# A change to a kernel

A Trainium2 kernel in raw Bass. Each change is traced through the code before it is run; then its result is given, and at the end why.

## The inputs

From the reference program:

~~~python
D_MODEL = 1024
BATCH = 1
SEQ = 256
DEPTH = 2
GRID_W = 64
CTX_LEN = 256
N_MIXERS = 3
N_MOD = 9
D_FF = 2816
MACARON_W = 0.5
NORM_EPS = 1e-6
NEG_INF = -1e9
DA_HEADS = 8
DA_HEAD_DIM = 64
DA_Q_BLOCK = 128
ROPE_BASE = 10000.0
ROPE_PAIRS = DA_HEAD_DIM // 4
NA_HEADS = 16
NA_HEAD_DIM = D_MODEL // NA_HEADS
NA_ROWS = 8
NA_COLS = 16
RW_HEAD = 64
RW_HEADS = D_MODEL // RW_HEAD
RW_DECAY_LORA = 64
RW_AAA_LORA = 64
RW_GATE_LORA = 160
RW_LN_EPS = 64e-5
RMS_EPS = 1e-6
Q_BLOCK = 128
MLA_HEADS = 4
MLA_NOPE = 64
MLA_ROPE = 32
MLA_V = 64
MLA_Q_LORA = 256
MLA_KV_LORA = 128
MLA_WIDTH = MLA_HEADS * MLA_V
ROPE_THETA = 10000.0
GDN_HEADS = 4
GDN_DK = 128
GDN_DV = 128
GDN_CONV = 4
GDN_CHUNK = 64
GDN_WIDTH = GDN_HEADS * GDN_DV
MOBA_HEADS = 4
MOBA_DH = 64
MOBA_BLOCK = 256
MOBA_TOPK = 3
MOBA_WIDTH = MOBA_HEADS * MOBA_DH
T5_BUCKETS = 32
T5_MAX_DIST = 2048
MIX_WIDTH = MLA_WIDTH + GDN_WIDTH + MOBA_WIDTH
IN_COLS = sum(IN_SIZES)
_drawn_inputs = setup_inputs
def setup_inputs(seed=0):
    out = dict(first_inputs(seed))
    for name, value in second_inputs(seed + 1).items():
        if name != "x":
            out[name + "_2"] = value
    return out
def setup_inputs(seed=0):
    import zlib
    import numpy as np
    out = dict(_drawn_inputs(seed))
    spreads = {}
    factors = {'da_subln_g': 3.15,
     'na_rpb': 5.884,
     'norm_w_2': 6.126,
     'mla_q_norm_2': 8.0,
     'mla_kv_norm_2': 8.0,
     'gdn_norm_w_2': 8.0,
     't5_table_2': 3.663,
     'final_norm_w_2': 2.808}
    for name, (base, spread) in spreads.items():
        noise = np.random.default_rng([zlib.crc32(name.encode()), seed]).standard_normal(out[name].shape)
        drawn = base * np.exp(spread * noise) if base else spread * noise
        out[name] = __import__('jax').numpy.asarray(drawn.astype(out[name].dtype))
    for name, factor in factors.items():
        out[name] = (out[name] * factor).astype(out[name].dtype)
    return out
~~~

## The kernel

This version passes the check below. Parts that the changes do not touch are left out, as marked.

~~~python
from contextlib import ExitStack, contextmanager
import numpy as np
import concourse.bass as bass
from concourse import mybir
F32 = mybir.dt.float32
F32R = mybir.dt.float32r
ALU = mybir.AluOpType
ACT = mybir.ActivationFunctionType
AX = mybir.AxisListType
P = 128
D = 1024
DC = D // P
CTX, SEQ = 256, 256
# ... lines 14 to 20 left out
SLOT = DC * 256
# ... lines 22 to 113 left out
    def up(self, k=1):
        self.n += k
        return self.now()
# ... lines 117 to 122 left out
    def take(self):
        bank = self.first + self.n % self.count
        free = self.n // self.count
        if self.turn is not None:
            free = self.turn + free
        return bank, self.up(), free
# ... lines 129 to 131 left out
        before = [t.n for t, _ in tallies]
# ... lines 133 to 144 left out
def build(nc, A, out, const, tab_dram, rows_dram):
    with ExitStack() as ctx:
        def sb(name, shape):
            return ctx.enter_context(nc.sbuf_tensor(name, shape, F32))
        def sem(name):
            return ctx.enter_context(nc.semaphore(name))
        banks = ctx.enter_context(nc.psum_tensor("banks", [P, 8, 512], F32))
        psum = [banks[:, b, :] for b in range(8)]
        hT = sb("hT", [P, DC, T])
        with nc.sbuf_tensor("scratch", [P, 2 * DC * T], F32) as scratch:
            pass
        uR = ctx.enter_context(nc.sbuf_tensor("uR", [P, 2, DC, T], F32R))
        with nc.sbuf_tensor("gR", [P, 2, F0, T], F32R) as gR:
# ... lines 158 to 161 left out
        wh = ctx.enter_context(nc.sbuf_tensor("wh", [P, 2, SLOT], F32R))
        wl = ctx.enter_context(nc.sbuf_tensor("wl", [P, 2, SLOT], F32R))
# ... lines 164 to 172 left out
        half = sb("half", [P, 2, T])
        rootR = ctx.enter_context(nc.sbuf_tensor("rootR", [P, 2, 2 * TT], F32R))
        identR = ctx.enter_context(nc.sbuf_tensor("identR", [P, P], F32R))
        with nc.sbuf_tensor("ada_buf", [P, 768 + DC * ADA_N], F32) as ada_buf:
# ... lines 177 to 182 left out
        negm = sb("negm", [P, 2, 2, 2])
# ... lines 184 to 278 left out
        w_hi = sem("w_hi")
        w_lo = sem("w_lo")
# ... lines 281 to 289 left out
        w_half = sem("w_half")
# ... lines 291 to 322 left out
        sc_full = sem("sc_full")
# ... lines 324 to 332 left out
        negm_ready = sem("negm_ready")
# ... lines 334 to 427 left out
        def steps(text):
            words = [word.split("@") for word in text.split()]
            return [((a.split(".")[0], *map(int, a.split(".")[1:])), [int(b) for b in "".join(rest)]) for a, *rest in words]
        HY_PE_BANKS = steps("""
# ... lines 432 to 435 left out
            L.3.0@3 Mq.1@6 L.2.1@4 W.15.0 Mr.1@3 P.3.0@25 P.2.1@64 W.15.1 L.4.0@3 W.13.0 L.3.1@2 P.4.0@54 As.0@6
            As.1@7 As.2@3 P.3.1@24 L.5.0@5 At.0@6 As.3@7 L.4.1@5 At.1@2 P.5.0@46 P.4.1@35 At.2@7 Av.0@2 L.6.0@4
            Av.1@6 Av.2@7 At.3@2 P.6.0@4 L.5.1@3 Av.3@5 W.13.1 P.5.1@76 W.12.0 L.6.1@2 F.1@4 W.12.1 F.2@3 F.3@5
            As.4@6 P.6.1@7 W.10.0 F.4@2 As.5@4 F.5@3 As.6@5 At.4@7 F.6@6 Av.4@2 As.7@3 At.5@4 At.6@7 Fs@5 Av.5@2
            W.10.1 Av.6@6 At.7@4 Fd.0@5 Fd.1@3 O.0.0 Av.7@2 O.0.1 O.0.2 O.0.3 O.1.0 O.1.1 O.2.0 O.2.1 O.3.0
            O.3.1""")
        HY_PE = [tok for tok, _ in HY_PE_BANKS]
        HY_ACT = [tok for tok, _ in steps("""
            Ld.0 We.5 Ld.1 We.7 S.5 Ld.2 We.6 S.7 We.14 Ld.3 S.6 Ld.4 We.4 Ld.5 We.3 S.4 Ld.6 We.0 S.3 We.11 Ld.7 Gt Ge
            We.1 Ld.8 T.4.0 De.1 De.0 Eg We.9 Ld.9 Mv.1 Mk.0 TY.0 Mv.0 Mk.1 L.1.0 We.8 Ld.10 TY.1 Mq.0 L.2.0 S.8
            We.2 Ld.11 L.1.1 T.8.0 T.8.1 L.3.0 Mq.1 L.2.1 We.15 Ld.12 L.4.0 L.3.1 As.0 As.1 L.5.0 At.0 As.2 L.4.1
            As.3 At.1 At.2 L.6.0 At.3 L.5.1 We.13 Ld.13 L.6.1 F.1 We.12 Ld.14 F.2 F.3 As.4 F.5 As.5 At.4 As.6 F.6
            At.5 As.7 At.6 U.0 We.10 U.2 At.7 U.4 U.6 Ld.15 Ld.16 Sq.0 Ld.17 Sq.1 Ld.18 Sq.2 Sq.3
            Ld.19""")]
        HY_DVE = [tok for tok, _ in steps("""
            Re.0 C.5 Re.1 C.7 Re.2 C.6 Re.3 St.1 Re.4 Di.1.1 C.4 Re.5 C.3 Di.1.0 Re.6 Sc.1.0 Sc.1.1 St.0 Ga Re.7
            Di.0.0 Gb Di.0.1 Sc.0.0 Cu Cb.1 Cb.0 Ms Re.8 Md.1 Md.0 KK.0 Me.1 Sc.0.1 TL.0 Xa.0 Re.9 Lm.1.0 Xt.0 QK.0
# ... lines 453 to 459 stand in the diff
            return l * len(same) + same.index(tok) + 1
        def last(l, order, *toks):
            return max(count(l, order, *tok) for tok in toks)
        def hy_products():
            plan, uses, full = {}, [0] * 8, dict.fromkeys("wg", 0)
            def take(key, kind, taken, counted=1):
                full[kind] += counted
                plan[key] = (taken, [uses[b] for b in taken], full[kind])
                for b in taken:
                    uses[b] += 1
            for l in range(LAYERS):
                for tok, taken in HY_PE_BANKS:
                    if tok[0] == "W":
                        b = HY_BLOCKS.index(tok[1])
# ... lines 474 to 478 left out
                    elif tok[0] == "O":
                        if tok[1] == 0 and tok[2] == 0:
                            for j in range(2):
                                take((l, "O", 0, j), "w", [j], j)
                        elif tok[1] == 3:
                            take((l, *tok), "w", [(6, 3)[tok[2]]])
                        elif tok[1] and tok[2] == 0:
                            take((l, "O", tok[1]), "w", [1 + tok[1]])
# ... lines 487 to 491 left out
        HY_DIAGS = [tok for tok in HY_DVE if tok[0] in ("Di", "Md", "Fd")]
        HY_STATS = [tok for tok in HY_DVE if tok[0] in ("St", "Ms", "Fs")]
        def hy_diag(tok):
            a = {"Di": lambda g, p: (8 * g + 4 * p, 4), "Md": lambda p: (16 + 2 * p, 2), "Fd": lambda p: (24 + 4 * p, 4)}[tok[0]](*tok[1:])
            return (*a, diags[HY_DIAGS.index(tok) % 2])
        HALF_W = STAT_W // 2
        TAIL = (FC - F0) * P
        STAGES = ["ffn00", "da", "ffn01", "ffn10", "na", "ffn11", "hy0", "hy1"]
        run = STAGES
        ADA_STAGES = ("ffn00", "ffn01")
        FILLS = {"ffn00": 2, "da": 1, "ffn01": 2, "ffn10": 2, "na": 1}
# ... lines 503 to 520 left out
        def da_products():
            plan, uses, full, turn = {}, [0] * 8, 0, 0
            def take(key, bank=None, counted=1):
                nonlocal full, turn
                full += counted
                if bank is None:
                    bank = turn % 2
                    turn += 1
                plan[key] = (bank, uses[bank], full)
                uses[bank] += 1
            for n in range(-8, -5):
                take(("unit", n), 6 if n == -6 else n + 10)
            for n in DA_STEPS:
                g, i = da_unit(n)
                if i is not None and n >= -5:
                    take(("unit", n), n + 10 if n < -4 else None)
# ... lines 537 to 542 left out
                if n in DA_TURNS:
                    take(("turn", n), None, 0)
                if n == DA_PIECE:
                    take(("ada", n), None, 0)
# ... lines 547 to 553 stand in the diff
            for m in range(-8, 24):
                bank = 6 if m == -6 else m + 10 if m < -4 else turn % 2
                turn += m >= -4
                full += 1
                plan["unit", m] = (bank, uses[bank], full)
# ... lines 559 to 566 left out
        SC0, TR0 = 32, 32
# ... lines 568 to 589 left out
        def _(sp):
# ... lines 591 to 598 left out
            def block_in(s, pairs):
                b = nblk.now()
                if not isinstance(b, int) or b >= 2:
                    sp.wait_ge(w_lo, b - 1)
# ... lines 603 to 724 left out
        def _(pe):
# ... lines 726 to 799 left out
            def head_together(os, u0):
                w = weights(0, DC, 256)
                late = [x[:, 1, 0:DC * 256].rearrange("p (k n) -> p k n", k=DC) for x in (wh, wl)]
                def unit(k, j):
                    return product_step(os[j], both(late if j == 2 else w, k, slice(j % 2 * P, j % 2 * P + P)),
                                        both(u2, k, slice(0, T)), k == 0, k == DC - 1)
                for k in range(DC):
# ... lines 807 to 815 left out
                    if k == 3:
                        head_mul(3)
                        pe.wait_ge(w_half, tl["half"].up())
# ... lines 819 to 840 left out
            def postnorm(st, c0):
# ... lines 842 to 868 left out
                to, n = run[run.index(st) + 1], FILLS.get(st, 0)
# ... lines 870 to 894 left out
            def weights(s, kc, width):
                pe.wait_ge(w_lo, tl["w"].up())
                return [w[:, s, 0:kc * width].rearrange("p (k n) -> p k n", k=kc) for w in (wh, wl)]
            def by_halves():
                pe.wait_ge(w_half, tl["half"].up())
                return [x[:, 0, :].rearrange("p (k n) -> p k n", k=DC) for x in (wh, wl)], (w_lo, tl["w"].up())
            def first_weights():
                w = weights(0, DC, 256)
                pe.wait_ge(w_half, tl["half"].up())
                return [w, [x[:, 1, 0:DC * 256].rearrange("p (k n) -> p k n", k=DC) for x in (wh, wl)]]
# ... lines 905 to 923 left out
            def da_heads():
# ... lines 925 to 934 left out
                os = [ga("unit", n) for n in range(-8, -5)]
                for ins in together(os, ws, lambda k: both(u2, k), [u0 + 2 * (k + 1) for k in range(DC)]):
                    ins.then_inc(ga_full, 1)
                w = weights(1, DC, 256)
                pe.wait_ge(ada_rows, tl["ada"].n)
                pe.wait_ge(ada_added, tl["ada"].n - 1)
                for n in DA_STEPS:
                    g, i = da_unit(n)
                    if i is not None:
                        if n >= -5 and i in (0, 2, 4):
                            w = weights((3 * g + i // 2) % 2, DC, 256)
                        if n >= -5:
                            o = ga("unit", n)
# ... lines 948 to 957 left out
                    if 0 <= m < len(items):
# ... lines 959 to 963 left out
                        for j in range(2):
                            ins = mm(banks[:, 2 + m % 2 * 2 + j, 0:nk], it["q"][j], it["k"][j], start=True, stop=True)
                        ins.then_inc(sc_full, 1)
# ... lines 967 to 1005 left out
                    if n == OUT_STEP:
                        for j in range(2):
                            pe.wait_ge(ga_free[j], GA_USES[j])
                        w = weights(0, DC, 256)
# ... lines 1010 to 1025 left out
            def na_heads():
# ... lines 1027 to 1030 left out
                def unit_bank(m):
                    slot, before, _ = NG["unit", m]
# ... lines 1033 to 1035 left out
                ws = first_weights()
# ... lines 1037 to 1040 left out
                w = weights(1, DC, 256)
                pe.wait_ge(ada_rows, tl["ada"].n)
                pe.wait_ge(ada_added, tl["ada"].n - 1)
                for m in NA_STEPS:
# ... lines 1045 to 1050 left out
                    if i is not None and m >= -5:
                        if m == -4:
                            w, all_in = by_halves()
                        elif i in (0, 2, 4):
                            w = weights((3 * g + i // 2) % 2, DC, 256)
# ... lines 1056 to 1065 left out
                    if j == 0 and 0 <= n - 1 < NA_N:
# ... lines 1067 to 1078 left out
                    if j == 0 and 0 <= n + 2 < NA_N:
                        b, it = n % 2, items[n + 2]
                        pe.wait_ge(qkv_ready, qkv0 + (n + 2) // 4 * 4 + 3 + it["pair"] % 2)
                        pe.wait_ge(sc_free[b], SC0 // 2 + (n + 2) // 2)
                        pe.wait_ge(bias_ready, n + 3)
                        for h in range(2):
                            mm(banks[:, 2 + 2 * b + h, :], it["q"][h], it["k"][h], start=True, stop=False)
                        for h in range(2):
                            ins = mm(banks[:, 2 + 2 * b + h, CTX:T], flip, maskb[:, h, :], start=False, stop=True)
                        ins.then_inc(sc_full, 1)
                    if 0 <= n < NA_N:
# ... lines 1090 to 1093 left out
                            ins = nc.tensor.transpose(psum[6][:, kt * P:kt * P + P], prob[:, n % 2, j, kt * P:kt * P + P], ident)
                        ins.then_inc(tr_full, 1)
                    if m == NA_OUT:
                        for b in range(2):
# ... lines 1098 to 1105 stand in the diff
                                               both(u2, k, slice(CTX, T)), k == 0, k == DC - 1)
                            if k == DC - 1:
                                ins.then_inc(gemm_full, 1)
                tl["qkv"].up(16)
                tl["v"].up(16)
                tl["probn"].up(NA_N)
                tl["probT"].up(2 * NA_N)
            def hybrid(l):
# ... lines 1114 to 1121 left out
                def take(*key):
                    taken, uses, _ = HP[(l, *key)]
                    for b, n in zip(taken, uses):
                        if n:
                            pe.wait_ge(hb_free[b], n)
                    return psum[taken[0]]
# ... lines 1128 to 1137 left out
                for tok in HY_PE:
                    kind, *at_ = tok
                    if kind == "W":
                        n, j = at_
                        b = HY_BLOCKS.index(n)
# ... lines 1143 to 1149 stand in the diff
                                return product_step(psum[c_][:, 0:SEQ], both(w[late if c_ == 2 else n], k, slice(c_ % 2 * P, c_ % 2 * P + P)),
# ... lines 1151 to 1158 stand in the diff
                            continue
                        all_in = None
                        if j == 0 and b == 2:
                            w[n], all_in = by_halves()
                            w["o"] = take("W", n)
                        elif j == 0:
                            w[n] = weights(b % 2, DC, width)
                            w["o"] = take("W", n)
                        elif b == 1:
                            weights(1, DC, width)
# ... lines 1169 to 1187 left out
                    elif kind == "St":
# ... lines 1189 to 1191 left out
                        for c_ in range(4):
                            for t in range(2):
                                src = qsq[:, c_, t * P:t * P + P] if g == 0 else hsq[:, 4 + c_, t * P:t * P + P]
                                ins = mm(o[:, 2 * c_ + t:2 * c_ + t + 1], src, ones[:, 0:1], start=True, stop=True)
                        ins.then_inc(hg_full, 1)
                    elif kind in ("Di", "Fd"):
                        _, _, d = hy_diag(tok)
                        pe.wait_ge(hd_ready, l * len(HY_DIAGS) + HY_DIAGS.index(tok) + 1)
# ... lines 1200 to 1277 left out
                    elif kind == "Fs":
# ... lines 1279 to 1285 left out
                    elif kind == "Ms":
                        pe.wait_ge(we_done, last(l, HY_ACT, ("We", 0), ("We", 1)))
                        o = take(*tok)
                        for t in range(2):
                            for k in range(2):
                                mm(o[:, t:t + 1], half[:, 0, k * SEQ + t * P:k * SEQ + t * P + P], ones[:, 0:1],
                                   start=(k == 0), stop=(k == 1))
                        for t in range(2):
                            ins = mm(o[:, 2 + t:3 + t], half[:, 1, t * P:t * P + P], ones[:, 0:1], start=True, stop=True)
                        ins.then_inc(hg_full, 1)
                    elif kind == "Md":
                        _, _, d = hy_diag(tok)
                        pe.wait_ge(hd_ready, l * len(HY_DIAGS) + HY_DIAGS.index(tok) + 1)
# ... lines 1299 to 1339 left out
                    elif kind == "As":
# ... lines 1341 to 1359 left out
                    elif kind == "At":
                        i = at_[0]
                        nt = items[i]["tile"] + 1
                        pe.wait_ge(hprob_ready, count(l, HY_DVE, "At", i))
# ... lines 1364 to 1368 left out
                    elif kind == "Av":
# ... lines 1370 to 1375 left out
                        pe.wait_ge(hprobT_ready, count(l, HY_ACT, "At", i))
# ... lines 1377 to 1382 left out
                    elif kind == "O":
                        b, j = at_
                        cols = slice(j * P, j * P + P)
                        if b == 0:
                            if j == 0:
                                w["out"] = weights(0, DC, 256)
                                w["two"] = [take("O", 0, c_) for c_ in range(2)]
                            pe.wait_ge(u_ready, u0 + DC + count(0, HY_DVE, "V", 2 * j))
                            for k in (2 * j, 2 * j + 1):
                                for c_ in range(2):
                                    ins = product_step(w["two"][c_][:, 0:SEQ], both(w["out"], k, slice(c_ * P, c_ * P + P)),
                                                       both(u2, k, slice(CTX, T)), k == 0, k == DC - 1)
# ... lines 1395 to 1401 stand in the diff
                        if b == 3:
                            w["o"] = take(*tok)
                        a = j * SEQ if b < 3 else 0
# ... lines 1405 to 1432 left out
            for st in run:
                c0, streams = shape_of(st)
                if st.startswith("ffn"):
                    u0 = tl["u"].n
                    tl["u"].up(DC * len(streams))
                    def gates(first, carries, halves=False):
                        for s in range(2):
                            if s and (carries or first and st != run[0]):
                                ada_turn()
                            if first and s == 0:
# ... lines 1443 to 1445 left out
                                else:
                                    made = together(os, first_weights(), lambda k: both(u2, k, slice(c0, T)),
                                                    [u0 + len(streams) * (k + 1) for k in range(DC)])
# ... lines 1449 to 1454 left out
                            else:
                                w = weights(s, DC, 2 * P)
# ... lines 1457 to 1482 left out
                elif st in ("da", "na"):
# ... lines 1484 to 1487 left out
                    for b in range(1, 4):
                        w = weights(b % 2, DC, 256)
# ... lines 1490 to 1514 left out
        def _(act):
            gemm, small = Banks(0, 4), Banks(4, 2)
            own = Tally()
            tl = {k: Tally() for k in ("h", "var", "n", "g", "gm", "sq", "negm", "probn", "pv", "o", "vh", "aa", "head",
                                       "yadd", "w0", "w1", "split", "ada", "p")}
            def do(ins, *signals):
                ins.then_inc(act_step, 1)
                act.wait_ge(act_step, own.up())
                for s in signals:
                    act.sem_inc(s, 1)
# ... lines 1525 to 1539 left out
            def fill_bank(to):
                return psum[0] if to in ("da", "na") else psum[6]
# ... lines 1542 to 1552 left out
            def scaled(l, sub, k, streams, src=None, *free):
                for s in streams:
                    a = slice(s * CTX, s * CTX + SEQ)
                    e = slice((s - streams[0]) * CTX, (s - streams[0]) * CTX + SEQ)
                    do(A_(yT[:, k, a], yT[:, k, a] if src is None else src[:, e], ACT.Copy,
                          scale=coefG[:, 3 * l + sub, k, s:s + 1]), *([*free, gy_ready] if s == streams[-1] else []))
            def scaled_and_squares(st, l, sub, k, streams, c0, src=None, *free):
                scaled(l, sub, k, streams, src, *free)
                do(A_(triple(st, k)[:, 1, c0:T], yT[:, k, c0:T], ACT.Square), sq2_ready)
            def last_scaled(l, sub, streams):
                act.wait_ge(p_ready, tl["p"].up())
                scaled(l, sub, DC - 1, streams)
# ... lines 1565 to 1608 left out
            def da_heads():
# ... lines 1610 to 1613 left out
                for n in DA_STEPS:
                    g, i = da_unit(n)
                    m = n + 1
                    if 0 <= m < len(items):
                        b, nk = m % 2, items[m]["nk"]
                        act.wait_ge(negm_ready, negm0 + m + 1)
# ... lines 1620 to 1647 left out
                    if n == DA_LEAD:
                        act.wait_ge(ga_full, GA["unit", 23][2])
# ... lines 1650 to 1659 left out
            def na_heads():
                negm0, probn0, pv0 = tl["negm"].n, tl["probn"].n, tl["pv"].n
                for m in NA_STEPS:
                    g, i = da_unit(m)
                    n, j = divmod(m, 2)
                    if j == 0 and 0 <= n + 1 < NA_N:
                        b = (n + 1) % 2
                        act.wait_ge(negm_ready, negm0 + n + 2)
# ... lines 1668 to 1692 left out
                    if m == NA_LEAD[0]:
                        act.wait_ge(ga_full, NG["unit", 23][2])
# ... lines 1695 to 1704 left out
            def hybrid(l):
# ... lines 1706 to 1716 left out
                for tok in HY_ACT:
# ... lines 1718 to 1822 left out
                    elif kind == "As":
                        i = at_[0]
                        b, nk = i % 2, items[i]["nk"]
                        act.wait_ge(peak_ready, count(l, HY_DVE, "As", i))
                        if i >= 2:
                            act.wait_ge(hg_full, HP[l, "At", i - 2][2])
# ... lines 1829 to 1850 left out
                    elif kind == "U":
                        k = at_[0]
                        act.wait_ge(hw_full, HP[l, "W", HY_BLOCKS[-1]][2])
                        if k == 0:
                            act.wait_ge(y_taken, last(l, HY_DVE, *[("Y", i) for i in range(4)]))
                        elif k == 6:
                            act.wait_ge(y_taken, last(l, HY_DVE, *[("Y", i) for i in range(4, 8)]))
                        else:
                            act.wait_ge(y_scaled, count(l, HY_DVE, "Fc", k // 2 - 1))
# ... lines 1860 to 1899 left out
            for st in run:
                c0, streams = shape_of(st)
# ... lines 1902 to 1911 left out
                if st.startswith("ffn"):
# ... lines 1913 to 1962 left out
                    for k in range(DC):
# ... lines 1964 to 1972 left out
                        if c0:
# ... lines 1974 to 1976 left out
                            elif k == DC - 1:
                                lead_front(SLOT // 2, SLOT, w_hi)
                        elif k == DC - 3:
                            lead_tail()
                        elif k == DC - 2:
                            lead_front(0, SLOT // 2, n0_half)
                            lead_front(SLOT // 2, TAIL, w_hi)
                        if k == DC - 1:
                            lead_columns()
                    last_scaled(l, sub, streams)
                    if FILLS.get(st) == 2:
                        ada_out(fill_bank(run[run.index(st) + 1]))
                elif st in ("da", "na"):
# ... lines 1990 to 1993 left out
                    for k in range(DC):
# ... lines 1995 to 2003 left out
                        else:
                            scaled_and_squares(st, l, sub, k, streams, c0, o, free)
                    last_scaled(l, sub, streams)
# ... lines 2007 to 2013 left out
        def _(pool):
# ... lines 2015 to 2020 left out
            for st in run:
                c0, streams = shape_of(st)
# ... lines 2023 to 2029 left out
                if st == "hy1":
                    root(2, 6)
                for tok in HY_STATS if st.startswith("hy") else ():
# ... lines 2033 to 2036 left out
                    elif tok[0] == "Fs":
# ... lines 2038 to 2042 left out
        def _(dve):
            gemm, small = Banks(0, 4), Banks(4, 2)
            own = Tally()
            tl = {k: Tally() for k in ("root", "wide", "silu", "exp", "pv", "aa", "sq", "sq2", "copy", "gy", "split", "uh", "gh", "ada", "half", "sums",
                                       "tail", "cols")}
            V = nc.vector
            def do(ins, *signals):
                ins.then_inc(vec_step, 1)
                dve.wait_ge(vec_step, own.up())
                for s in signals:
                    dve.sem_inc(s, 1)
# ... lines 2054 to 2098 left out
            def norm(to, c0, streams, k, rs):
                if to in SUB:
                    V.tensor_tensor(yT[:, k, c0:T], hT[:, k, c0:T], rs[:, 0:T - c0], ALU.mult).then_inc(n_ready, 1)
                else:
                    scale = vec[:, 0, V_NW + int(to[2]) * DC + k:V_NW + int(to[2]) * DC + k + 1]
                    stt(yT[:, k, CTX:T], hT[:, k, CTX:T], scale, rs[:, CTX - c0:T - c0]).then_inc(n_ready, 1)
            def low(to, streams, k):
                a = slice(CTX * streams[0], T)
                if k == 1 and FILLS.get(run[run.index(to) - 1]) == 2:
                    dve.wait_ge(ada_full, tl["ada"].n + 2)
                dve.wait_ge(uh_ready, tl["uh"].up())
                V.tensor_tensor(uR[:, 1, k, a], yT[:, k, a], uR[:, 0, k, a].bitcast(F32),
                                ALU.subtract).then_inc(u_ready, len(streams))
            def head_norm(to):
                rs, free = product(small)
                b = tl["split"].n + 1
# ... lines 2115 to 2127 left out
                low(to, [0, 1], 0)
                plain(6)
                low(to, [0, 1], 1)
                plain(7)
                low(to, [0, 1], 2)
                low(to, [0, 1], 3)
                dve.wait_ge(w_hi, tl["split"].up())
                rest_columns(b, 0, w_half)
                rest_columns(b, 1, w_lo)
                for n in range(2):
                    ada_add()
                coef_in(0, 0, slice(4, DC))
                dve.sem_inc(n_ready, 4)
# ... lines 2141 to 2153 stand in the diff
                do(V.tensor_tensor(wl[:, s, 0:n], wraw[:, s, 0:n], wh[:, s, 0:n].bitcast(F32), ALU.subtract), w_lo)
            def rest_next():
                b = tl["split"].n
                if b < len(SIZES):
                    rest(b % 2, SIZES[b])
            def rest_columns(b, j, *signals, ks=slice(0, DC)):
                def half_of(x):
                    return x[:, b % 2, :].rearrange("p (k n) -> p k n", k=DC)[:, ks, j * P:j * P + P]
                do(V.tensor_tensor(half_of(wl), half_of(wraw), half_of(wh).bitcast(F32), ALU.subtract), *signals)
            def rest_halves():
                b = tl["split"].n
                dve.wait_ge(n0_half, tl["half"].up())
                rest_flat(b, 0, SLOT // 2, w_half)
                dve.wait_ge(w_hi, tl["split"].up())
                rest_flat(b, SLOT // 2, SLOT, w_lo)
            def rest_flat(b, a, e, *signals):
                s = b % 2
                do(V.tensor_tensor(wl[:, s, a:e], wraw[:, s, a:e], wh[:, s, a:e].bitcast(F32), ALU.subtract), *signals)
            def residual(st, c0, streams, chunk, to):
# ... lines 2173 to 2182 left out
                for k in range(DC - 1):
# ... lines 2184 to 2188 left out
                    elif k == DC - 3:
                        b = tl["split"].n
                        dve.wait_ge(w_hi, tl["split"].up())
# ... lines 2192 to 2197 left out
                    if feed and c0 and k == DC - 2:
                        b = tl["split"].n
                    elif feed and k == DC - 3:
                        b = tl["split"].n
# ... lines 2202 to 2206 left out
                elif feed:
                    dve.wait_ge(n0_half, tl["half"].up())
                    rest_flat(b, 0, SLOT // 2)
                else:
                    rest_flat(b, SLOT // 2, SLOT, w_lo)
# ... lines 2212 to 2214 left out
                if feed and c0:
                    dve.wait_ge(n0_half, tl["half"].up())
                    rest_flat(b, 0, SLOT // 4)
                elif feed:
                    dve.wait_ge(w_hi, tl["split"].up())
                    rest_flat(b, SLOT // 2, TAIL, w_lo)
# ... lines 2221 to 2231 left out
                else:
                    dve.wait_ge(n1_half, tl["cols"].up())
                    rest_columns(b + 1, 0, ks=slice(0, DC // 2))
# ... lines 2235 to 2242 left out
                if feed and c0:
                    dve.wait_ge(w_hi, tl["split"].up())
                    rest_flat(b, SLOT // 2, SLOT, w_lo)
                else:
                    rest_columns(b + 1, 0, w_half, ks=slice(DC // 2, DC))
# ... lines 2248 to 2264 left out
                if feed and c0:
                    dve.wait_ge(n1_half, tl["cols"].up())
                    rest_columns(b, 0, w_half)
                rs, free2 = product(small)
                for k in range(DC):
                    dve.wait_ge(vec_step, added[k])
                    norm(to, c0, streams, k, rs)
                    if k:
                        low(to, streams, k - 1)
# ... lines 2274 to 2277 left out
                low(to, streams, DC - 1)
                dve.sem_inc(free, 1)
                dve.sem_inc(free2, 1)
                if FILLS.get(st) == 2:
                    ada_add(psum[1] if to in ("da", "na") else psum[7])
                dve.wait_ge(w_hi, tl["split"].up())
                rest_columns(b, 1, w_lo)
# ... lines 2285 to 2289 left out
            def da_heads():
                items = list(da_items())
                exp0, pv0 = tl["exp"].n, tl["pv"].n
                for n in DA_STEPS:
                    g, i = da_unit(n)
                    m = n + 1
                    if 0 <= m < len(items):
                        b, nk = m % 2, items[m]["nk"]
                        dve.wait_ge(sc_full, m + 1)
                        do(V.reduce_max(negm[:, b, 1, :], banks[:, 2 + 2 * b:4 + 2 * b, 0:nk], AX.X, negate=True), negm_ready)
# ... lines 2300 to 2323 left out
                    if i is not None:
                        if i >= 4:
                            slot, _, full = GA["unit", n]
# ... lines 2327 to 2329 left out
                        if j is not None:
# ... lines 2331 to 2333 left out
                            do(V.tensor_tensor(half[:, 0, 0:SEQ], psum[slot][:, 0:SEQ], c("sin"), ALU.mult), ga_free[slot])
                            do(V.tensor_tensor(x, x, c("cos"), ALU.mult))
                            do(V.tensor_tensor(x, x, half[:, 0, 0:SEQ], ALU.add), rope_ready)
# ... lines 2337 to 2355 left out
            def na_heads():
                items = list(na_items())
                exp0, pv0 = tl["exp"].n, tl["pv"].n
                def tables(n):
                    p, t = items[n]["pair"], items[n]["tile"]
                    if n:
                        dve.wait_ge(sc_full, SC0 + n)
# ... lines 2363 to 2368 left out
                                  ap=[raw.ap[0], [T if t and 2 * p >= HH else SPAN, 2], [RPB_C, ROWS], [1, GRID_W]])
                    def over(name):
                        a = c(name)
                        return bass.AP(tensor=a.tensor, offset=a.offset, ap=[a.ap[0], [0, 2], [0, ROWS], [1, GRID_W]])
# ... lines 2373 to 2385 stand in the diff
                        do(V.reciprocal(rsum[:, b, 1, :], rsum[:, b, 0, :]))
                        for h in range(2):
                            x = prob[:, b, h, :]
                            do(V.tensor_scalar(x, x, rsum[:, b, 1, h:h + 1], None, ALU.mult), *([probn_ready] if h else []))
                    if m - 1 > -7 and split_unit(*da_unit(m - 1)):
                        rest_next()
                    p, r = divmod(m - 5, 4)
                    if r == 0 and 0 <= p < 8:
                        dve.wait_ge(pv_done, pv0 + 2 * p + 2)
# ... lines 2395 to 2400 stand in the diff
                    if i is not None:
                        if i >= 4:
                            slot, _, full = NG["unit", m]
                            dve.wait_ge(ga_full, full)
# ... lines 2405 to 2410 left out
                    if m == NA_REST[0]:
                        dve.wait_ge(n0_half, tl["half"].up())
                        rest_flat(tl["split"].n, 0, SLOT // 2)
                    elif m == NA_REST[1]:
                        b = tl["split"].n
                        dve.wait_ge(w_hi, tl["split"].up())
                        rest_flat(b, SLOT // 2, SLOT, w_lo)
                tl["exp"].up(NA_N)
                tl["pv"].up(NA_N)
                obank[0] += 8
            def hybrid(l):
                if l:
# ... lines 2423 to 2431 stand in the diff
                items = list(hy_items())
                root0 = tl["root"].n
                tl["root"].up(len(HY_STATS))
# ... lines 2435 to 2452 left out
                for tok in HY_DVE:
                    kind, *at_ = tok
                    if kind == "Re":
# ... lines 2456 to 2477 left out
                    elif kind in ("Di", "Fd", "Md"):
                        a, nt, d = hy_diag(tok)
                        of = {"Di": ("St", *at_[0:1]), "Fd": ("Fs",), "Md": ("Ms",)}[kind]
                        n = HY_DIAGS.index(tok)
                        if n >= 2:
                            dve.wait_ge(hg_full, HP[(l, *HY_DIAGS[n - 2])][2])
                        dve.wait_ge(root_ready, root0 + HY_STATS.index(of) + 1)
# ... lines 2485 to 2571 left out
                    elif kind == "Fs":
                        o, free = product(hg_full, *tok)
                        statistics(o, free, [(24, 32, 0, 1.0 / P, EPS)])
                    elif kind == "Fz":
# ... lines 2576 to 2579 left out
                    elif kind == "Fc":
                        p = at_[0]
                        o, free = product(hg_full, "Fd", p)
# ... lines 2583 to 2600 left out
                    elif kind == "Mr":
# ... lines 2602 to 2604 left out
                        tmp = two(half[0:MLA_QK, 0, :])
# ... lines 2606 to 2608 left out
                    elif kind == "Mp":
                        o, free = product(hg_full, *tok)
                        do(V.tensor_tensor(half[64:96, 0, 0:SEQ], o[64:96, 0:SEQ], c("sin96")[64:96, :], ALU.mult), free)
                        do(V.tensor_tensor(half[64:96, 1, 0:SEQ], mk[64:96, 0, :], c("cos96")[64:96, :], ALU.mult))
                        do(V.tensor_tensor(mk[64:96, :, :], rep(half[64:96, 0, 0:SEQ], 4), rep(half[64:96, 1, 0:SEQ], 4),
                                           ALU.add), mp_ready)
                    elif kind == "As":
# ... lines 2616 to 2618 left out
                        do(V.reduce_max(negm[:, b, 1, :], two(o)[:, :, 0:nk], AX.X, negate=True), peak_ready)
                    elif kind == "At":
                        i = at_[0]
                        b, nk = i % 2, items[i]["nk"]
                        dve.wait_ge(hexp_ready, count(l, HY_ACT, "As", i))
# ... lines 2624 to 2627 left out
                    elif kind == "Y":
                        i = at_[0]
                        k, t = i // 2, items[i]["tile"]
                        o, free = product(hg_full, "Av", i)
# ... lines 2632 to 2637 stand in the diff
                        V.tensor_tensor(uR[:, 1, k:k + 2, CTX:T], yc[:, k:k + 2, :],
                                        uR[:, 0, k:k + 2, CTX:T].bitcast(F32), ALU.subtract).then_inc(u_ready, 1)
                    elif kind == "Ss":
# ... lines 2641 to 2646 left out
                    elif kind == "Oe":
# ... lines 2648 to 2653 left out
                        if b == 3:
                            for j in range(2):
                                k = 2 * b + j
                                o, free = product(hw_full, "O", b, j)
                                do(V.tensor_tensor(hT[:, k, CTX:T], hT[:, k, CTX:T], o[:, 0:SEQ], ALU.add), free, h_ready)
                                weighted(k)
                        elif b == 0:
                            dve.wait_ge(hw_full, HP[l, "O", 0, 1][2])
                            do(V.tensor_tensor(x, x, banks[:, 0:2, 0:SEQ], ALU.add), hb_free[0], hb_free[1], h_ready, h_ready)
                        else:
                            o, free = product(hw_full, "O", b)
# ... lines 2665 to 2692 left out
            for j in range(2):
                do(V.tensor_tensor_reduce(half[:, 0, 0:64], lamv[:, 128 * j:128 * j + 64],
# ... lines 2695 to 2698 left out
            for st in run:
                c0, streams = shape_of(st)
                to = run[run.index(st) + 1] if st != run[-1] else None
                if st == run[0]:
                    head_norm(st)
                if st.startswith("ffn"):
# ... lines 2705 to 2707 left out
                    for part, kc in enumerate((F0, FC - F0)):
                        ada = [(tl["ada"], 1)] if st in ADA_STAGES else []
                        alone = [c0 > 0 and part == 0, c0 > 0]
                        def gate_pair(i, first, last):
                            for s in range(2):
# ... lines 2713 to 2715 left out
                                do(V.tensor_tensor(half[:, s, 0:w], half[:, s, 0:w], o[:, 0:w], ALU.mult),
# ... lines 2717 to 2723 left out
                                do(V.tensor_tensor(gR[:, 1, k:k + 1, c0:T], half[:, s:s + 1, 0:w],
# ... lines 2725 to 2729 left out
                        with repeat(dve, kc // 2 - sum(alone), (gemm, 4), (own, 6 + len(ada)), (tl["silu"], 2), (tl["gh"], 2),
                                    (tl["split"], 2), *ada) as i:
                            for s in range(2):
# ... lines 2733 to 2737 left out
                                do(V.tensor_tensor(half[:, s, 0:w], half[:, s, 0:w], o[:, 0:w], ALU.mult),
# ... lines 2739 to 2742 left out
                                do(V.tensor_tensor(gR[:, 1, k, c0:T], half[:, s:s + 1, 0:w],
# ... lines 2744 to 2772 left out
                    residual(st, c0, streams, add, to)
                elif st in ("da", "na"):
# ... lines 2775 to 2790 left out
                    residual(st, c0, streams, copied, to)
# ... lines 2792 to 2820 left out
~~~

## The check

Each version is built for the chip and then run in the instruction-level simulator with its race detector on. The run must end, and the outputs must be finite and agree with the reference within bounds. A version can fail by a data race, a semaphore race, a deadlock, NaN or inf, wrong values, a read of memory that it has not written, or a refusal by the build. The simulator fills memory that was never written with NaN and refuses most reads of bytes that still belong to an earlier tile.

## Change 1, to the kernel above

~~~diff
--- before.py
+++ after.py
@@ -453,7 +453,7 @@
             Lm.2.0 KK.1 QK.1 Me.0 Mp TL.1 Xa.1 P.1.0 C.8 Lm.1.1 Lm.3.0 Xt.1 P.2.0 Lm.2.1 Re.10 P.1.1 Lm.4.0 Re.11
             Lm.3.1 Dv Mr.1 P.3.0 P.2.1 Mr.0 Lm.5.0 Re.12 Lm.4.1 P.4.0 As.0 As.1 Dq At.0 P.3.1 At.1 As.2 As.3 Lm.5.1
             Lm.6.0 At.2 P.5.0 At.3 Y.0 P.4.1 Y.2 Y.1 P.6.0 Lm.6.1 Y.3 P.5.1 Re.13 Re.14 P.6.1 As.4 F.4 At.4 As.5
-            As.6 At.5 Y.4 At.6 Fz As.7 Fs Y.5 At.7 Fd.0 Fd.1 Y.6 V.0 Fc.0 Fc.1 V.2 Y.7 V.4 V.6 Re.15 Oe.0 Re.16 Oe.1
+            As.6 At.5 Y.4 At.6 Fz As.7 Fs Y.5 At.7 Fd.0 Fd.1 Y.6 V.0 Fc.0 Fc.1 V.2 Y.7 V.4 V.6 Rc Oe.0 Re.16 Oe.1
             Re.17 Ss.1 Oe.2 Re.18 Ss.2 Oe.3""")]
         def count(l, order, *tok):
             same = [x for x in order if x[0] == tok[0]]
@@ -547,7 +547,9 @@
             return plan, uses
         GA, GA_USES = da_products()
         NA_STEPS = range(-8, 36)
-        NA_OUT = 28
+        NA_OUT = 26
+        NA_KS = [26, 27, 28, 29, 30, 31, 33, 35]
+        NA_EARLY = 24
         NA_N = 16
         def na_products():
             plan, uses, full, turn = {}, list(GA_USES), GA["spread", 7][2], 0
@@ -1098,8 +1100,8 @@
                             pe.wait_ge(ga_free[b], NG_USES[b])
                         w = weights(0, DC, 256)
                         os = [gbank() for c_ in range(2)]
-                    k = m - NA_OUT
-                    if 0 <= k < DC:
+                    if m in NA_KS:
+                        k = NA_KS.index(m)
                         pe.wait_ge(on_ready, tl["on"].up())
                         for c_ in range(2):
                             ins = product_step(os[c_][:, 0:SEQ], both(w, k, slice(c_ * P, c_ * P + P)),
@@ -1143,7 +1145,10 @@
                         width = HY[n][1]
                         if b == 0:
                             late = HY_BLOCKS[1]
-                            w[n], w[late] = first_weights()
+                            w[n] = weights(0, DC, 256)
+                            if l == 0:
+                                pe.wait_ge(w_half, tl["half"].up())
+                            w[late] = [x[:, 1, 0:DC * 256].rearrange("p (k n) -> p k n", k=DC) for x in (wh, wl)]
                             take("W", n)
                             w["o"] = take("W", late)
                             def unit(k, c_):
@@ -1151,8 +1156,12 @@
                                                     both(u2, k, slice(CTX, T)), k == 0, k == DC - 1)
                             for k in range(DC):
                                 pe.wait_ge(u_ready, u0 + k + 1)
-                                for c_ in range(3 if k < DC // 2 else 2):
+                                for c_ in range(3 if k < DC // 2 and (l == 0 or k == DC // 2 - 1) else 2):
                                     ins = unit(k, c_)
+                                if l and k == DC // 2 - 2:
+                                    pe.wait_ge(w_half, tl["half"].up())
+                                    for e in range(k + 1):
+                                        unit(e, 2)
                             ins.then_inc(hw_full, 1)
                             for k in range(DC // 2, DC):
                                 unit(k, 2)
@@ -1395,7 +1404,12 @@
                             if j == 3:
                                 ins.then_inc(hw_full, 1)
                             continue
-                        if j == 0:
+                        if b == 1:
+                            pe.wait_ge(*((w_lo, tl["w"].up()) if j else (w_half, tl["half"].up())))
+                            w["out"] = [x[:, 1, :].rearrange("p (k n) -> p k n", k=DC) for x in (wh, wl)]
+                            if j == 0:
+                                w["o"] = take("O", 1)
+                        elif j == 0:
                             w["out"] = weights(b % 2, DC, 256)
                             if b < 3:
                                 w["o"] = take("O", b)
@@ -2141,13 +2155,16 @@
                 for k in range(4, DC):
                     low(to, [0, 1], k)
                 dve.sem_inc(free, 1)
-            def first_norm(to, c0, streams):
+            def first_norm(to, c0, streams, b):
                 rs, free = product(small)
                 for k in range(DC + 1):
                     if k < DC:
                         norm(to, c0, streams, k, rs)
                     if k:
                         low(to, streams, k - 1)
+                    if k == 2:
+                        dve.wait_ge(w_hi, tl["split"].up())
+                        rest_columns(b, 0, w_half)
                 dve.sem_inc(free, 1)
             def rest(s, n=SLOT):
                 dve.wait_ge(w_hi, tl["split"].up())
@@ -2373,13 +2390,15 @@
                     x = maskb[:, :, :].rearrange("p h (r n) -> p h r n", r=ROWS)
                     do(V.tensor_tensor(x, raw, over("win"), ALU.mult))
                     do(V.tensor_tensor(x, x, over("notwin"), ALU.add), bias_ready)
+                def peak(n):
+                    b = n % 2
+                    dve.wait_ge(sc_full, SC0 + n + 1)
+                    do(V.reduce_max(negm[:, b, 1, :], banks[:, 2 + 2 * b:4 + 2 * b, :], AX.X, negate=True), negm_ready)
                 for m in NA_STEPS:
                     g, i = da_unit(m)
                     n, j = divmod(m, 2)
-                    if j == 0 and 0 <= n + 1 < NA_N:
-                        b = (n + 1) % 2
-                        dve.wait_ge(sc_full, SC0 + n + 2)
-                        do(V.reduce_max(negm[:, b, 1, :], banks[:, 2 + 2 * b:4 + 2 * b, :], AX.X, negate=True), negm_ready)
+                    if m < NA_EARLY and j == 0 and 0 <= n + 1 < NA_N:
+                        peak(n + 1)
                     if j == 0 and 0 <= n < NA_N:
                         b = n % 2
                         dve.wait_ge(exp_ready, exp0 + n + 1)
@@ -2395,6 +2414,8 @@
                         do(V.tensor_copy(bigc[:, p, CTX:T], psum[7][:, 0:SEQ]), o_taken, head_ready)
                     if j == 1 and 0 <= n + 3 < NA_N:
                         tables(n + 3)
+                    if m > NA_EARLY and j == 1 and 0 <= n + 2 < NA_N:
+                        peak(n + 2)
                     if m == NA_TURN:
                         slot = NG["turn", m][0]
                         ada_add(psum[slot], ga_free[slot])
@@ -2423,9 +2444,7 @@
                     pair_variance()
                     own_parts(CTX)
                     b = tl["split"].n
-                    dve.wait_ge(w_hi, tl["split"].up())
-                    rest_columns(b, 0, w_half)
-                    first_norm("hy1", CTX, [1])
+                    first_norm("hy1", CTX, [1], b)
                     rest_columns(b, 1, w_lo)
                 dve.sem_inc(v_hyb, 1)
                 do(V.memset(convin[:, :, 0:PAD], 0.0))
@@ -2632,6 +2651,11 @@
                         dve.wait_ge(we_done, count(l, HY_ACT, "We", 2 if k < 2 else 15))
                         gate = (mgate if k < 2 else cgate)[:, k % 2, t * P:t * P + P]
                         do(V.tensor_tensor(yc[:, (0, 1, 6, 7)[k], t * P:t * P + P], o[:, 0:P], gate, ALU.mult), free, y_taken)
+                    elif kind == "Rc":
+                        b = tl["split"].n
+                        dve.wait_ge(w_hi, tl["split"].up())
+                        rest_columns(b, 0, w_half)
+                        rest_columns(b, 1, w_lo)
                     elif kind == "V":
                         k = at_[0]
                         dve.wait_ge(uh_ready, tl["uh"].up())
~~~

### Trace

1. The diff, hunk by hunk.
   - `HY_DVE`: `Re.15` becomes `Rc`. This touches `wl` and signals `w_half` as well as `w_lo`.
   - Constants: `NA_OUT` goes from 28 to 26; `NA_KS` and `NA_EARLY = 24` are new.
   - PE, `na_heads`: the output product takes its `k` from `NA_KS`. It touches the banks of `gbank()` and the `on_ready` count.
   - PE, `hybrid`, block 0: in layer 1 the `w_half` wait moves inside the k loop, and third-unit products are caught up there.
   - PE, `O.1`: it waits on `w_half` for j=0 and `w_lo` for j=1, using slot 1 of `wh` and `wl`.
   - DVE, `first_norm`: takes `b` and runs `rest_columns(b, 0, w_half)` at k == 2.
   - DVE, `na_heads`: the peak becomes `peak(n)`, called at two places. It touches `negm`, PSUM banks 2 to 5, `sc_full` and `negm_ready`.
   - DVE, `hybrid`: the old wait and `rest_columns` before `first_norm` go.
   - DVE: a handler for `Rc`.

2. `Rc` against `O.1`. `Rc` takes `b = tl["split"].n`, waits `w_hi` with `tl["split"].up()`, then issues `rest_columns(b, 0, w_half)` and `rest_columns(b, 1, w_lo)`. That is one `w_half` and one `w_lo` per layer. PE takes one `tl["half"].up()` at j=0 and one `tl["w"].up()` at j=1, so the counts agree. PE reads slot 1. O.1 follows sixteen W blocks and O.0, so it is block 17 of the layer and odd; the two column halves cover 8 × 256 = 2048 = `SLOT`. The `w_lo` total is unchanged for `sp.wait_ge(w_lo, b - 1)`. The body of `Re` is left out, so its exact equivalence is not judged. The printed counts close this.

3. Block 0 of layer 1. Which products does unit 2 receive? With DC = 8, DC//2 = 4. At k=0 and k=1, `range(2)` is used, so none. At k=2, `range(2)`, then the wait on `w_half`, then e = 0, 1, 2. At k=3, `range(3)` issues unit 2 for k=3. After the loop, k = 4 to 7 follow. Every k occurs once, in order, with start at e=0 and stop at 7. `ins` stays the product of the main loop, and the last one (k=7, unit 1) carries `hw_full`. The half tally rises once in each layer. Closed.

4. Does `first_norm` at k == 2 deadlock with that wait? DVE has by then issued `low` for k=0 and 1. It waits `w_hi`, which the old code awaited even earlier, then signals `w_half`, then goes on. PE waits `w_half` after `u_ready` for k=2, that is after `low(2)`, which DVE issues at k == 3, after the signal. No cycle lies between these two engines.

5. `NA_OUT = 26` and `NA_KS`. The list has eight entries, 26, 27, 28, 29, 30, 31, 33, 35, all inside `range(-8, 36)`, so `on_ready` is still taken eight times. Pair p is copied out by DVE at m = 4p + 5: pair 5 at 25 (used by PE at 31), pair 6 at 29 (used at 33), pair 7 at 33 (used at 35). The producers of `on_ready` and the value of `NA_TURN` are left out, so no finding is made here.

6. The peaks of `na_heads`, item by item. Sixteen are needed, items 0 to 15. The first call stands under `m < NA_EARLY and j == 0 and 0 <= n + 1 < NA_N`.
   - m = -2: n = -1, `peak(0)`.
   - m = 0: n = 0, `peak(1)`.
   - m = 10: n = 5, `peak(6)`.
   - m = 22: n = 11, `peak(12)`.
   - m = 24: 24 < 24 is false, so no call.

   This place yields items 0 to 12, thirteen calls.

7. The second call stands under `m > NA_EARLY and j == 1 and 0 <= n + 2 < NA_N`.
   - m = 23: j = 1, n = 11, so item 13 would be its target, but 23 > 24 is false.
   - m = 25: n = 12, `peak(14)`.
   - m = 27: n = 13, `peak(15)`.
   - m = 29: n = 14, n + 2 = 16, refused.

   Is item 13 reached anywhere? The old code did it at m = 24 with n + 1 = 13. The even place now stops at 12 and the odd place starts at 14. `peak(13)` is never issued, and `negm_ready` rises 15 times over the stage instead of 16.

8. The consumer. ACT executes `act.wait_ge(negm_ready, negm0 + n + 2)` when j == 0 and 0 <= n + 1 < 16: item 13 at m = 24 needs negm0 + 14, item 14 at m = 26 needs negm0 + 15, item 15 at m = 28 needs negm0 + 16. The stage can supply at most negm0 + 15. The only `negm_ready` signal printed in this stage is in `peak`, and the old body signalled once per item.

9. Does anything stop sooner? At DVE m = 24 the wait `exp0 + 13` is for item 12, whose peak exists. At m = 25, `peak(14)` waits `SC0 + 15`. PE forms scores 14 at m = 24 under `sc_free[0] >= SC0 // 2 + 7`; the seven even items 0 to 12 supply that once ACT has finished item 12. `peak(14)` raises `negm_ready` to 14, so ACT starts item 13, whose own peak is missing.

10. What does item 13 then use? Its row of `negm` is `b = 1`, last written by `peak(11)`. That value is finite and ordered, and it is a stale shift. A softmax shift largely cancels in the division by the sum, so this need not give NaN at once. Its scores in banks 4 and 5 precede scores 14 in the PE queue, where the Trainium skill's tensor engine page has matmuls completing in program order, so `SC0 + 15` covers them.

11. DVE m = 26 waits `exp0 + 14`, which item 13 supplies. At m = 27, `peak(15)` waits `SC0 + 16`; PE issues scores 15 at its m = 26, once item 13 has freed banks 4 and 5. `negm_ready` becomes negm0 + 15 and item 14 passes. Rewriting `negm[:, 1]` at this point follows the exp of item 13, by the wait at m = 26, so no unordered pair appears.

12. Item 15. ACT stands at negm0 + 16 for ever. DVE passes m = 28 (item 14's exp) and at m = 30, n = 15, executes `dve.wait_ge(exp_ready, exp0 + n + 1)`, that is exp0 + 16, which ACT must supply. DVE stops. PE then lacks the normalised probabilities of item 15. No engine can add the missing increment: the later `negm_ready` producers stand in hy0, behind these waits on the same DVE queue.

13. Ranking. The lost `peak(13)` is certain on every schedule and stops the run in the `na` stage, before any hybrid change is reached. The stale maximum of item 13 would be only a value error and is met inside a run that does not end. The moved output product depends partly on lines left out, and nothing printed makes it fail earlier. The forecast is a hang, with ACT waiting for the sixteenth peak.

Verdict before the run: it deadlocks (chance of passing: 3 in 100).

### Result

The version deadlocked.

~~~text
DeadlockException: Deadlock detected!
simulate(): machine quiescent with 41 timeline(s) still parked — deadlock:
  core 0 I-14263: parked on SemWait { wait: SyncWait { sync_type: semaphore, id: 183, ant_name: Some("negm_ready"), wait_mode: sem_ge_imm, wait_value: Some(48), wait_reg: None }, receive_overhead_ns: 4 }
  core 0 I-16157: parked on SemWait { wait: SyncWait { sync_type: semaphore, id: 159, ant_name: Some("var_ready"), wait_mode: sem_ge_imm, wait_value: Some(18), wait_reg: None }, receive_overhead_ns: 35 }
  core 0 I-19336: parked on SemWait { wait: SyncWait { sync_type: semaphore, id: 136, ant_name: Some("uh_ready"), wait_mode: sem_ge_imm, wait_value: Some(53), wait_reg: None }, receive_overhead_ns: 7 }
[cut]
~~~

## Trying a fix

Step 7 found this fault and step 12 its end. The `negm_ready` wait for 48 fits `negm0 + 16`, with `negm0` likely 32; 47 arrives without `peak(13)`. The printed `var_ready` and `uh_ready` waits likely follow; the list is cut. The even call must include `NA_EARLY`.

~~~diff
--- before.py
+++ after.py
@@ -2398,5 +2398,5 @@
                     g, i = da_unit(m)
                     n, j = divmod(m, 2)
-                    if m < NA_EARLY and j == 0 and 0 <= n + 1 < NA_N:
+                    if m <= NA_EARLY and j == 0 and 0 <= n + 1 < NA_N:
                         peak(n + 1)
                     if j == 0 and 0 <= n < NA_N:
~~~

The even call now issues items 0 to 13 and the odd call 14 and 15, sixteen in order. `peak(13)` returns to its old place, after item 11's exp; items 14 and 15 stay early, each behind the exp that frees its `negm` row. The remaining risk is what the hang hid: the output product at 26 against left-out bank turns, and the unreached hybrid changes with their `w_half` counts. A pass is likelier. Chance of passing: 83 in 100.

The patched version passed the check.

The run confirms that the missing sixteenth signal was the fault. The patch cures it: `peak(13)` is taken again, at its old place and with no added wait, while items 14 and 15 keep their earlier place. It gives up only an earlier maximum for item 13, which the change never supplied. The even call was not the only place that could be widened, as "must" above implies: an odd test that admits m = 23 would issue `peak(13)` too, but that was not run. The moved output product and the hybrid hunks passed together; none was tested alone, and the patched version was not run on a chip.

## Why change 1 failed

A wait needs increments that add up to the count it names, and none of these may depend on that wait being passed. Before the change one even-step test with one offset took every item, so items and signals could not drift apart. A chip would hang too, since the Trainium skill's page on debugging hangs lists unsatisfiable semaphore waits as a cause; not run.

The trace in hindsight. Steps 6 to 8 decided it: thirteen even calls, then items 14 and 15, and a consumer that needs sixteen.

Step 12 is false where it says "the later `negm_ready` producers stand in hy0": the printed hybrid maximum signals `peak_ready`, and no later `negm_ready` increment is printed. The conclusion holds without it. The same step puts DVE's stop at m = 30 on exp0 + 16, which the message does not show: only DVE waits on `uh_ready` in the printed code, so DVE likely stopped at another wait, in lines left out. The missing increment on ACT is the same either way.

The patched version keeps the other hunks, so its pass shows that `Rc` and `NA_KS`, on which steps 2 and 5 left questions open, do not fail in the simulator; it does not show that `Rc` does the same as `Re.15`. The stale maximum of item 13, raised in step 10, is gone there, since `peak(13)` runs before `peak(14)`.

To carry over. When a change splits one loop's calls between two guarded places with different offsets, list the item each trip reaches at the boundary and compare the number of signals with the consumer's last wait.
